# A change to a kernel

A Trainium2 kernel in raw Bass. Each change is traced through the code before it is run; then its result is given, and at the end why.

## The inputs

From the reference program:

~~~python
D_MODEL = 2048
BATCH = 1
SEQ = 256
DEPTH = 2
N_MIXERS = 2
N_META = 16
BLOCK = 128
WINDOW = 128
A_HEAD_DIM = 64
A_Q_HEADS = D_MODEL // A_HEAD_DIM
A_KV_HEADS = A_Q_HEADS // 8
A_GROUP = A_Q_HEADS // A_KV_HEADS
A_WIDTH = A_Q_HEADS * A_HEAD_DIM
A_KV_WIDTH = A_KV_HEADS * A_HEAD_DIM
A_IN = 2 * A_WIDTH + 2 * A_KV_WIDTH
B_HEAD_DIM = 128
B_HEADS = D_MODEL // B_HEAD_DIM
B_WIDTH = B_HEADS * B_HEAD_DIM
B_IN = 4 * B_WIDTH
B_PAD = BLOCK - N_META
N_BUCKETS = 32
MAX_DISTANCE = 128
N_A_LAYERS = (DEPTH + 1) // 2
N_B_LAYERS = DEPTH // 2
DEEPNORM_ALPHA = (2.0 * DEPTH) ** 0.25
DEEPNORM_BETA = (8.0 * DEPTH) ** -0.25
LN_EPS = 1e-5
NEG = -1e30
kernel_name = "hybrid_swa_sink_stickbreak_deepnorm"
_drawn_inputs = setup_inputs
def setup_inputs(seed: int = 0) -> dict:
    key = jax.random.key(seed)
    ks = jax.random.split(key, 10)
    f32 = jnp.float32
    nrm = jax.random.normal
    x = nrm(ks[0], (BATCH, SEQ, D_MODEL), f32)
    meta_tokens = nrm(ks[1], (N_META, D_MODEL), f32)
    rel_bias = 0.5 * nrm(ks[2], (N_BUCKETS, A_Q_HEADS), f32)
    w_in_a = nrm(ks[3], (N_A_LAYERS, D_MODEL, A_IN), f32) * D_MODEL ** -0.5
    sinks_a = 0.5 * nrm(ks[4], (N_A_LAYERS, A_Q_HEADS), f32)
    w_out_a = nrm(ks[5], (N_A_LAYERS, A_WIDTH, D_MODEL), f32) * (A_WIDTH ** -0.5 * DEEPNORM_BETA)
    w_in_b = nrm(ks[6], (N_B_LAYERS, D_MODEL, B_IN), f32) * D_MODEL ** -0.5
    w_out_b = nrm(ks[7], (N_B_LAYERS, B_WIDTH, D_MODEL), f32) * (B_WIDTH ** -0.5 * DEEPNORM_BETA)
    ln_g = 1.0 + 0.02 * nrm(ks[8], (DEPTH, D_MODEL), f32)
    ln_b = 0.02 * nrm(ks[9], (DEPTH, D_MODEL), f32)
    return {"x": x, "meta_tokens": meta_tokens, "rel_bias": rel_bias,
            "w_in_a": w_in_a, "sinks_a": sinks_a, "w_out_a": w_out_a,
            "w_in_b": w_in_b, "w_out_b": w_out_b, "ln_g": ln_g, "ln_b": ln_b}
def setup_inputs(seed=0):
    import zlib
    import numpy as np
    out = dict(_drawn_inputs(seed))
    spreads = {}
    factors = {'rel_bias': 3.276, 'sinks_a': 35.307}
    for name, (base, spread) in spreads.items():
        noise = np.random.default_rng([zlib.crc32(name.encode()), seed]).standard_normal(out[name].shape)
        drawn = base * np.exp(spread * noise) if base else spread * noise
        out[name] = __import__('jax').numpy.asarray(drawn.astype(out[name].dtype))
    for name, factor in factors.items():
        out[name] = (out[name] * factor).astype(out[name].dtype)
    return out
~~~

## The kernel

This version passes the check below. Parts that the changes do not touch are left out, as marked.

~~~python
import numpy as np
import concourse.bass as bass
from concourse import mybir
from contextlib import ExitStack
D = 2048
META = 16
SEQ = 256
T = META + SEQ
BLK = 128
KT = D // 128
HALF = KT // 2
CW = 256
# ... lines 13 to 34 left out
P_OUT_A = P_Q0 + 2 * A_ITERS
P_B = P_OUT_A + D // CW
B_ITERS = 8
P_OUT_B = P_B + 4 * B_ITERS
N_PAIRS = P_OUT_B + D // CW
N_CHUNKS = 2 * N_PAIRS
RAW_SLOTS = 2
SPLIT_SLOTS = 4
SPINS_0 = 16
WORK = 2 * 2 * D
RW = 512
QUARTER = KT // 4
ROW_ITERS = D // RW
def trunk(nc, xT, chunks, rel_bias, sinks, onehot, tab_mask, consts, ln_cols, ln_rows, table, out):
    f32, f32r = mybir.dt.float32, mybir.dt.float32r
    ALU, ACT, AX = mybir.AluOpType, mybir.ActivationFunctionType, mybir.AxisListType
    with ExitStack() as ctx:
# ... lines 52 to 55 left out
        raw = sb("raw", [128, RAW_SLOTS, HALF, CW])
        w_hi = sb("w_hi", [128, SPLIT_SLOTS, HALF, CW], f32r)
        w_lo = sb("w_lo", [128, SPLIT_SLOTS, HALF, CW], f32r)
        h = sb("h", [128, KT, T])
        x_hi = sb("x_hi", [128, KT, T], f32r)
        x_lo = sb("x_lo", [128, KT, T], f32r)
        og_hi = sb("og_hi", [128, KT, T], f32r)
        og_lo = sb("og_lo", [128, KT, T], f32r)
# ... lines 64 to 69 left out
        ln_gb = sb("ln_gb", [128, 2, KT])
# ... lines 71 to 74 left out
        k_hi_cur, k_lo_cur = og_hi[:, KT - 1, :], og_lo[:, KT - 1, :]
# ... lines 76 to 80 left out
        def carve(sizes):
            at, views = 0, {}
            for name, shape in sizes:
                n = int(np.prod(shape))
                v = work[:, at:at + n]
# ... lines 86 to 90 left out
                at += n
            assert at <= WORK, (at, WORK)
# ... lines 93 to 101 left out
        x_flat = [x.rearrange("p a b -> p (a b)") for x in (x_hi, x_lo)]
        ahead = [[x[:, n * HALF * T:n * HALF * T + HALF * CW].rearrange("p (k c) -> p k c", c=CW) for x in x_flat]
# ... lines 104 to 108 left out
        row_gb, scaled_r, stats_row = h_flat[0:2, 0:1024], h_flat[:, 1024:2048], h_flat[0:2, 2048:2176]
        stats = small.rearrange("p a b -> p (a b)")[:, 0:2]
        bank = [ctx.enter_context(nc.psum_tensor(f"bank{n}", [128, 512], f32)) for n in range(8)]
        acc = bank[0:2]
        scores = bank[2:4]
        pt_bank, tab_bank, o_a = bank[4:6], bank[6], bank[7]
        z_bank, o_b, v_turned = bank[2:4], bank[5].rearrange("p (a b) -> p a b", b=SEQ), bank[6]
        row_acc = [bank[2 * j:2 * j + 2] for j in range(ROW_ITERS)]
        last_acc = (bank[7], bank[4])
        k_acc_0 = bank[5:7]
        v_acc = bank[2:4]
        AHEAD = {(P_B - 1, 1): ahead[0], (P_B, 0): ahead[1]}
# ... lines 121 to 128 stand in the diff
                at = SLOTS.get((P, half), at)
            return w_hi[:, at, :, :], w_lo[:, at, :, :]
        def scores_at(i, c):
            if isinstance(i, int) and i == 0 and c >= 2:
                return bank[4 + c]
            return (bank[2], bank[3], bank[6], bank[2])[c]
        v_acc_0 = (bank[4], bank[7])
        spin_bank = bank[7]
        raw_loaded = [sem(f"raw_loaded{s}") for s in range(RAW_SLOTS)]
        hi_ready, lo_ready, half_used = sem("hi_ready"), sem("lo_ready"), sem("half_used")
        tile_full = [sem("tile_full0"), sem("tile_full1")]
        tile_free = [sem("tile_free0"), sem("tile_free1")]
# ... lines 141 to 165 left out
        quarter_used = sem("quarter_used")
# ... lines 167 to 178 left out
        kv_raw = raw.rearrange("p s k c -> p (s k c)").rearrange("p (k s c) -> p k s c", s=2, c=CW)
# ... lines 180 to 182 left out
        def kv_views(n):
            if n < len(KV_PARTS):
                lo, hi = KV_PARTS[n]
                return [(kv_raw[:, k, :, :],) + tuple(w[:, 0:2, k, :] for w in (w_hi, w_lo)) for k in range(lo, hi)]
            chunk, lo, hi = KV_1_PARTS[n - len(KV_PARTS)]
            return [(kv_1_raw[chunk][:, lo:hi, :], w_hi[:, chunk, lo:hi, :], w_lo[:, chunk, lo:hi, :])]
# ... lines 189 to 191 left out
        def _(sp):
            def load(n, slot):
                sp.dma_start(raw[:, slot, :, :].rearrange("p t c -> p (t c)"), chunks[n]) \
# ... lines 195 to 215 left out
            def store(j, c, ready, count):
                sp.wait_ge(ready, count)
                sp.dma_start(out[j * 128:(j + 1) * 128, c * 512:(c + 1) * 512],
                             f["r"][:, j, c * 512:(c + 1) * 512]).then_inc(stored, 16)
            for c in range(4):
                store(0, c, out_ready, c + 1)
            store(1, 2, out_ready, 5)
            store(1, 0, act_out, 1)
            store(1, 3, out_ready, 6)
            store(1, 1, act_out, 2)
            sp.wait_ge(stored, 16 * 8)
        @block.tensor
# ... lines 228 to 237 stand in the diff
                    for u, k in order:
                        kt = half * HALF + k
                        if early and (half, u, k) == (0, 1, 0):
                            early()
                        if late and (half, u, k) == (1, 0, 4):
                            late()
                        if kt == 0 and not banks:
                            pe.wait_ge(tile_free[u], P if free_at is None else free_at)
                        if x_from and u == 0 and kt in x_from[1]:
                            pe.wait_ge(x_from[0], x_from[1].index(kt) + 1)
                        whi, wlo = hi_part[:, k, :], lo_part[:, k, :]
                        part = slice(u * 128, u * 128 + 128)
                        if token_major:
                            o = acc[u][:, 0:CW]
                            terms = ((m_hi[:, kt, part], whi), (m_lo[:, kt, part], whi),
                                     (m_hi[:, kt, part], wlo))
                        else:
                            o = (banks or acc)[u][:, 0:cols.stop - cols.start]
                            terms = ((whi[:, part], m_hi[:, kt, cols]), (whi[:, part], m_lo[:, kt, cols]),
                                     (wlo[:, part], m_hi[:, kt, cols]))
                        for n, (l, r) in enumerate(terms):
                            last = mm(o, l, r, start=(kt == 0 and n == 0), stop=(kt == KT - 1 and n == 2))
                        if half == 0 and (u, k) == order[-1]:
                            last.then_inc(half_used, 1)
                        if kt == KT - 1:
                            last.then_inc(tile_full[u], 1)
                    if half == 0 and between:
                        between()
            ALL, SEQ_COLS = slice(0, T), slice(META, T)
# ... lines 267 to 270 left out
            def first_terms(chunk, u, k):
                kt = k + HALF * (chunk // 2)
                o = (acc, v_acc)[chunk % 2][u][:, 0:T]
                whi, wlo = (w[:, chunk, k, u * 128:u * 128 + 128] for w in (w_hi, w_lo))
                mm(o, whi, x_hi[:, kt, :], start=(kt == 0), stop=False)
                mm(o, whi, x_lo[:, kt, :], start=False, stop=False)
                return mm(o, wlo, x_hi[:, kt, :], start=False, stop=(kt == KT - 1))
# ... lines 278 to 280 left out
            def term_by_term(k):
                tiles = [(o[u][:, 0:T], w_hi[:, c, k, u * 128:u * 128 + 128], w_lo[:, c, k, u * 128:u * 128 + 128])
# ... lines 283 to 289 left out
                for o, whi, _ in tiles:
                    mm(o, whi, x_hi[:, k, :], start=(k == 0), stop=False)
                pe.wait_ge(x_lo_ready, part + 1)
                for o, whi, _ in tiles:
                    mm(o, whi, x_lo[:, k, :], start=False, stop=False)
                pe.wait_ge(kv_lo, k + 1)
                for o, _, wlo in tiles:
                    mm(o, wlo, x_hi[:, k, :], start=False, stop=False)
# ... lines 298 to 305 left out
            last.then_inc(half_used, 1)
            for k in range(HALF):
# ... lines 308 to 310 left out
                for u in range(2):
                    last = first_terms(2, u, k)
                    if k == HALF - 1:
                        last.then_inc(tile_full[u], 1)
            for u in range(2):
                for k in range(HALF):
# ... lines 317 to 319 left out
                    if (u, k) == (0, 0):
                        last.then_inc(half_used, 1)
                last.then_inc(tile_full[u], 1)
# ... lines 323 to 340 left out
            project(P_Q0, x_hi, x_lo, ALL, between=values_a, free_at=P_K + 1)
            def scores_of(i, u):
# ... lines 343 to 345 left out
                banks = [scores_at(i, 2 * u + h2) for h2 in range(2)]
                if not (isinstance(i, int) and i == 0):
                    pe.wait_ge(scores_read, 2 * (4 * i + u))
                elif u:
                    pe.wait_ge(tab_ready, 2)
                for rows, (lo, n), q_cut in ((128, (0, 272), slice(0, 128)), (128, (272, 144), slice(128, 256)),
                                             (16, (416, 16), slice(256, 272))):
                    for step, (q, k) in enumerate(((q_hi, k_hi_cur), (q_hi, k_lo_cur), (q_lo, k_hi_cur))):
                        for h2 in range(2):
                            part = slice(64 * h2, 64 * h2 + 64)
                            m = mm(banks[h2][0:rows, lo:lo + n], q[part, u, q_cut], k[part, 0:n],
# ... lines 357 to 359 left out
            def turn_a(i, pair):
                n = 2 * i + pair
                for b in range(2):
# ... lines 363 to 365 left out
                    if b == 0 and not (isinstance(n, int) and n == 0):
# ... lines 367 to 375 left out
            def value_a(i, pair):
# ... lines 377 to 379 left out
                if not (isinstance(n, int) and n == 0):
                    pe.wait_ge(o_read, n)
                pe.wait_ge(pt_copied, 2 * (n + 1))
                for step in range(3):
                    for b in range(2):
                        cols = slice(64 * b, 64 * b + 64)
                        x, o = a["pt"][:, b, :], o_a[cols, 0:T]
                        n, l, r = ((T, a["V_cur"][:, 0, cols], x[:, 0:PT_K1]),
                                   (144, a["V_cur"][:, 1, cols], x[:, PT_K1:PT_K2]),
                                   (16, a["VL_cur"][:, cols], x[:, PT_K2:SW]))[step]
# ... lines 390 to 392 left out
            project(P_Q0 + 1, x_hi, x_lo, ALL, early=lambda: scores_of(0, 0),
                    between=lambda: scores_of(0, 1))
            def body_a(i, last):
                Pg = P_Q0 + 2 * i
                project(Pg, x_hi, x_lo, ALL, between=lambda: turn_a(i - 1, 0))
# ... lines 398 to 401 left out
                project(Pg + 1, x_hi, x_lo, ALL, between=lambda: value_a(i - 1, 1))
# ... lines 403 to 410 left out
            project(P_OUT_A, og_hi, og_lo, ALL, x_from=(og_lo_ready, list(range(KT))), between=last_heads,
# ... lines 412 to 415 left out
            project(P_OUT_A + 1, og_hi, og_lo, ALL, between=shift_mean)
            with pe.Fori(1, 3) as j:
                for p in range(2):
                    project(P_OUT_A + 2 * j + p, og_hi, og_lo, ALL)
            project(P_B - 2, og_hi, og_lo, ALL)
# ... lines 421 to 428 left out
            project(P_B - 1, og_hi, og_lo, ALL)
            pe.wait_ge(c_summed, KT - 1)
            on_tokens(token_mean, ln["c_sum"], first=True)
            pe.wait_ge(tile_free[1], P_B)
            on_tokens(token_mean, h[:, KT - 1, :], last=True).then_inc(mean_ready, 1)
            pe.wait_ge(sq_summed, KT - 1)
            on_tokens(token_sq, ln["sq_sum"], first=True)
            pe.wait_ge(sq_ready, KT)
            on_tokens(token_sq, ln["sq"][:, 1, :], last=True).then_inc(mean_ready, 1)
            for n, rows in enumerate((ln["c_sum"], h[:, KT - 1, :])):
# ... lines 439 to 449 left out
            def scores_b(i):
                for u in range(2):
                    pe.wait_ge(tile_free[u], P_B + 4 * i + 2)
# ... lines 453 to 480 left out
            def turn_values(i):
                for u in range(2):
                    pe.wait_ge(tile_free[u], P_B + 4 * i + 3)
# ... lines 484 to 499 left out
            def queries_and_keys_0():
                for half in range(2):
                    for k in range(HALF):
                        kt = half * HALF + k
                        tiles = []
                        for pair in range(2):
                            hi_part, lo_part = split_views(P_B + pair, half)
                            cols, banks = ((SEQ_COLS, acc), (ALL, k_acc_0))[pair]
                            for u in range(2):
                                part = slice(u * 128, u * 128 + 128)
                                tiles.append((banks[u][:, 0:cols.stop - cols.start], hi_part[:, k, part],
                                              lo_part[:, k, part], x_hi[:, kt, cols], x_lo[:, kt, cols]))
                        if k == 0:
                            pe.wait_ge(lo_ready, 2 * (P_B + 1) + half - 3)
                        if kt == 0:
                            for u in range(2):
                                pe.wait_ge(tile_free[u], P_B)
                            pe.wait_ge(pt_copied, PT_A)
                            pe.wait_ge(x_hi_ready, X_A + 1)
                            for o, whi, wlo, xh, _ in tiles:
                                mm(o, whi, xh, start=True, stop=False)
                                mm(o, wlo, xh, start=False, stop=False)
                        pe.wait_ge(x_lo_ready, X_A + kt + 1)
                        for n, (o, whi, wlo, xh, xl) in enumerate(tiles):
                            if kt:
                                mm(o, whi, xh, start=False, stop=False)
                            last = mm(o, whi, xl, start=False, stop=False)
                            if kt:
                                last = mm(o, wlo, xh, start=False, stop=(kt == KT - 1))
                            if kt == KT - 1:
                                last.then_inc(tile_full[n % 2], 1)
                            if kt == HALF - 1 and n % 2:
                                last.then_inc(half_used, 1)
                            elif kt < HALF - 1 and n == 1:
                                last.then_inc(first_step, 1)
            def body_b(i):
                P = P_B + 4 * i
# ... lines 537 to 550 stand in the diff
                body_b(i)
            def residual_rows():
                pe.wait_ge(h_offset, KT)
                pe.wait_ge(o_read, O_A + KT)
                pe.wait_ge(pt_copied, PT_A + 2 * B_ITERS)
                for n in range(8):
                    j, tg = n // 4, n % 4
                    if n >= 6:
                        pe.wait_ge(r_ready, n - 5)
                    for q in range(4):
                        m = nc.tensor.transpose(bank[2 + n % 6][:, q * 128:(q + 1) * 128],
                                                h[:, 4 * tg + q, META + 128 * j:META + 128 * (j + 1)], ident[:])
                    m.then_inc(ht_ready, 1)
                pe.wait_ge(og_lo_ready, O_A + KT)
# ... lines 565 to 571 stand in the diff
                    for n, (m, w) in enumerate(terms):
                        last = mm(o[:, 0:cols.stop - cols.start], m[:, kt, part], w,
                                  start=(kt == 0 and n == 0), stop=(kt == KT - 1 and n == 2))
                return last
            def quarter_arrived(j, c):
                pe.wait_ge(lo_ready, 2 * P_OUT_B + 4 * j + c - 3)
            pe.wait_ge(og_lo_ready, O_A + HALF)
            for j in range(ROW_ITERS - 1):
                if j == 1:
                    pe.wait_ge(r_ready, 8)
                for c in range(4):
                    quarter_arrived(j, c)
                    for u in range(2):
                        if j == 0 and c == 0:
                            pe.wait_ge(tile_free[u], P_OUT_B)
                        last = row_quarter(row_acc[j][u], u, c, slice(0, RW))
                        if c == 3:
                            last.then_inc(tile_full[u], 1)
                        elif u == 1:
# ... lines 591 to 593 left out
            for c in range(4):
                quarter_arrived(ROW_ITERS - 1, c)
                last = row_quarter(row_acc[ROW_ITERS - 1][0], 0, c, slice(0, RW))
# ... lines 597 to 600 left out
                    last = row_quarter(last_acc[n], 1, c, slice(n * CW, (n + 1) * CW))
                last.then_inc(last_full, 1)
            pe.wait_ge(r_ready, 8)
            for c in range(2):
                pe.wait_ge(r_scaled, c + 1)
                mm(bank[2 + c][:], ident[:], scaled_r[:, c * 512:(c + 1) * 512], start=True, stop=False)
            pe.wait_ge(tile_free[0], P_OUT_B + 3)
            pe.wait_ge(stats_ready, 2)
            nc.tensor.transpose(acc[0][0:2, 0:128], stats, ident[:]).then_inc(stats_turned, 1)
            pe.wait_ge(row_gb_loaded, 16)
            pe.wait_ge(stats_copied, 1)
            for c in range(2):
# ... lines 613 to 620 stand in the diff
            if isinstance(P, int) and (P, half) in FREE:
                eng.wait_ge(*FREE[P, half])
            else:
                eng.wait_ge(half_used if half == 0 else tile_full[1], P - 1)
        def step_done(eng, n):
            if 2 * n >= HALF:
                eng.wait_ge(*((first_step, 2 * n - HALF + 3) if 2 * n < 2 * HALF - 2 else (half_used, P_B + 1)))
        @block.scalar
        def _(act):
            A = nc.scalar.activation
# ... lines 631 to 640 stand in the diff
                A(dst, src[u][:, cols], ACT.Copy, scale=scale).then_inc(tile_free[u], 1)
            def x_part(n):
                act.wait_ge(x_loaded[n], 16)
                cut = slice(*X_PARTS[n])
                A(x_hi[:, cut, :], h[:, cut, :], ACT.Copy).then_inc(x_hi_ready, 1)
            def guess_rstd(y, v, ready, at, done):
                act.wait_ge(ready, at)
                A(y, v, ACT.Ln).then_inc(rs_guess, 1)
                act.wait_ge(rs_guess, done + 1)
                A(y, y, ACT.Exp, scale=-0.5).then_inc(rs_guess, 1)
            def kv_part_hi(n):
                if n == 0:
                    return
                act.wait_ge(kv_loaded[n], 16)
                for r, h_part, _ in kv_views(n):
                    A(h_part, r, ACT.Copy).then_inc(kv_hi, 1)
# ... lines 657 to 660 left out
            split_hi(2, 0)
            for u in range(2):
                evac(P_K, u, a["kT"][:, u, :], slice(0, T))
            split_hi(2, 1)
            for u in range(2):
                evac(P_V, u, a["gate"][:, u, :], slice(0, T))
            split_hi(3, 0)
            act.wait_ge(setup_loaded, 16 * 5)
            flat = setup["consts"].rearrange("p a b -> p (a b)")
            for dst, lo, n in ((ident_r, 0, 128), (mask_r, 128, 256 + 2 * META), (neg_upper_r, 512, 128),
                               (neg_ones_r, 640, 128)):
                A(dst[:], flat[:, lo:lo + n], ACT.Copy).then_inc(consts_ready, 1)
            for u in range(2):
                act.wait_ge(vt_ready, u + 1)
                A(a["V"][:, :, u * 128:(u + 1) * 128],
                  pt_bank[u][:, 0:256].rearrange("p (a b) -> p a b", b=128), ACT.Copy).then_inc(v_copied, 1)
                A(a["VL"][0:16, u * 128:(u + 1) * 128], pt_bank[u][0:16, 256:384], ACT.Copy).then_inc(v_copied, 1)
            split_hi(3, 1)
            def queries(P, i, us=range(2)):
                if not (isinstance(i, int) and i == 0):
# ... lines 681 to 683 left out
            def queries_hi(i):
                act.wait_ge(tile_free[1], P_Q0 + 1 if isinstance(i, int) and i == 0 else P_Q0 + 2 * i)
                A(q_hi, a["q"], ACT.Copy).then_inc(q_hi_ready, 1)
            queries(P_Q0, 0)
            queries_hi(0)
            split_hi(4, 0)
            split_hi(4, 1)
            def exps(i, cs=range(4)):
                act.wait_ge(shift_step, 2 * (i + 1))
                for c in cs:
                    for s, (lo, n, rows) in enumerate(((0, 272, 128), (272, 144, 128), (416, 16, 16))):
                        col = 4 * s + c
                        t = a["t"][0:rows, c, lo:lo + n]
                        A(t, t, ACT.Exp, bias=neg_max[0:rows, col:col + 1],
                          accum_out=row_sum[0:rows, col:col + 1]).then_inc(probs_exp, 1)
                if 3 in cs:
                    A(sink_exp, sink_shift, ACT.Exp).then_inc(probs_exp, 1)
            def copies(i, pair):
                n = 2 * i + pair
                if not (isinstance(n, int) and n == 0):
                    act.wait_ge(pv_done, 2 * n)
                for b in range(2):
                    act.wait_ge(pt_ready, 2 * n + b + 1)
                    A(a["pt"][:, b, :], pt_bank[b][:, 0:SW], ACT.Copy).then_inc(pt_copied, 1)
            def gate_tanh(P, i):
                for u in range(2):
                    act.wait_ge(tile_full[u], P + 1)
                    if not (isinstance(i, int) and i == 0):
                        act.wait_ge(o_read, 2 * i)
                    A(a["gate"][:, u, :], acc[u][:, 0:T], ACT.Tanh, scale=0.5).then_inc(gate_exp, 1)
            def gated_hi(i, pair):
                act.wait_ge(o_read, 2 * i + pair + 1)
                A(og_hi[:, 2 * i + pair, :], a["og"], ACT.Copy).then_inc(og_hi_ready, 1)
            split_hi(5, 0)
# ... lines 718 to 722 left out
            split_hi(5, 1)
            def body_a(i, last):
                Pg = P_Q0 + 2 * i
                if isinstance(i, int) and i == 1:
                    copies(i - 1, 0)
                    split_hi(Pg + 2, 0)
                else:
                    split_hi(Pg + 2, 0)
# ... lines 731 to 733 left out
                split_hi(Pg + 2, 1)
                copies(i - 1, 1)
                exps(i)
                if not last:
                    split_hi(Pg + 3, 0)
                gated_hi(i - 1, 1)
                if last:
                    gate_tanh(Pg + 1, i)
                    split_hi(Pg + 3, 0)
                else:
                    queries(Pg + 1, i + 1)
                split_hi(Pg + 3, 1)
# ... lines 746 to 755 left out
            def square(t, u, ready, count):
                act.wait_ge(ready, count)
                if not (isinstance(t, int) and t + u < 2):
                    act.wait_ge(sq_summed, t + u - 1)
                A(ln["sq"][:, u, :], h[:, t + u, :], ACT.Square).then_inc(sq_ready, 1)
            split_hi(P_OUT_A + 2, 0)
            split_hi(P_OUT_A + 2, 1)
            act.wait_ge(mean_ready, 1)
            A(ln["shift"], bank[2][:, 0:T], ACT.Copy, scale=float(D // CW)).then_inc(shift_ready, 1)
            for u in range(2):
                square(0, u, c_ready, u + 1)
            for n in range(6):
                P = P_OUT_A + 1 + n
                split_hi(P + 2, 0)
                if P >= P_B - 3:
                    split_hi(P + 2, 1)
                for u in range(2):
                    square(2 + 2 * n, u, tile_free[u], P + 1)
                if P < P_B - 3:
                    split_hi(P + 2, 1)
            for half in range(2):
                split_hi(P_B + 1, half)
            for u in range(2):
                square(KT - 2, u, tile_free[u], P_B)
            guess_rstd(ln["rstd"], ln["var"], ln_step, 4, 0)
            def offset(n):
                for t in (2 * n, 2 * n + 1):
                    act.wait_ge(x_lo_ready, X_A + t + 1)
                    A(h[:, t, :], h[:, t, :], ACT.Identity, bias=ln_gb[:, 1, t:t + 1]).then_inc(h_offset, 1)
            for n in range(KT // 2):
                step_done(act, n)
# ... lines 787 to 808 stand in the diff
                        A(b["kT"][:, T:T + META], k_acc[u][:, SEQ:T], ACT.Copy)
# ... lines 810 to 820 stand in the diff
                    act.wait_ge(z_ready, 2 * i + n + 1)
                    A(w, z, ACT.Abs).then_inc(sp_abs, 1)
                for n, (z, w) in enumerate(parts):
                    act.wait_ge(sp_abs, 2 * i + n + 1)
                    A(w, w, ACT.Exp, scale=-1.0).then_inc(sp_exp, 1)
                for n, (z, w) in enumerate(parts):
                    act.wait_ge(sp_exp, 2 * i + n + 1)
                    A(w, w, ACT.Ln, bias=1.0).then_inc(sp_ln, 1)
                for u in range(2):
# ... lines 830 to 840 stand in the diff
                act.wait_ge(vtb_ready, 2 * i + 1)
# ... lines 842 to 855 stand in the diff
            body_b(0)
            with act.Fori(1, B_ITERS) as i:
                body_b(i)
            act.wait_ge(og_lo_ready, O_A + KT)
            act.dma_start(f["gb"], ln_rows.to_broadcast([128, 2, D])).then_inc(rows_loaded, 16)
            for n in range(8):
                j, tg = n // 4, n % 4
                act.wait_ge(ht_ready, n + 1)
                A(f["r"][:, j, tg * 512:(tg + 1) * 512], bank[2 + n % 6][:], ACT.Copy, scale=ALPHA) \
                    .then_inc(r_ready, 1)
            act.dma_start(row_gb, ln_rows[0, :, 0:1024]).then_inc(row_gb_loaded, 16)
            for j in range(ROW_ITERS - 1):
# ... lines 868 to 874 stand in the diff
            A(stats_row, acc[0][0:2, 0:128], ACT.Copy).then_inc(stats_copied, 1)
            act.wait_ge(fin_step, 10)
            for c in range(2):
                act.wait_ge(sums_ready, c + 1)
                A(f["r"][:, 1, c * 512:(c + 1) * 512], bank[2 + c][:], ACT.Identity, scale=bn_mv[:, 1, 2:3]) \
                    .then_inc(act_out, 1)
# ... lines 881 to 888 stand in the diff
                 .then_inc(lo_ready, 1)
            def x_rest(n):
                cut = slice(*X_PARTS[n])
                dve.wait_ge(x_hi_ready, n + 1)
                V.tensor_tensor(x_lo[:, cut, :], h[:, cut, :], x_hi[:, cut, :].bitcast(f32), ALU.subtract) \
                 .then_inc(x_lo_ready, 1)
            V.memset(small[:], 0.0).then_inc(sink_ready, 1)
            for n in range(2):
                V.memset(pt_bank[n][:, PT_M:SW], 0.0).then_inc(banks_cleared, 1)
            def kv_part_lo(n):
                dve.wait_ge(kv_loaded[n], 16)
                for m, (r, h_part, l_part) in enumerate(kv_views(n)):
# ... lines 901 to 914 left out
            split_lo(2, 0)
            split_lo(2, 1)
# ... lines 917 to 926 left out
            split_lo(3, 0)
            split_lo(3, 1)
            queries_lo(0)
            split_lo(4, 0)
# ... lines 931 to 933 left out
            def row_maxima(i):
                dve.wait_ge(bias_loaded, 80 * (i + 1))
                for c in range(4):
                    if c % 2 == 0 and not (isinstance(i, int) and i == 0):
# ... lines 938 to 968 left out
            def gated(P, i, pair):
                dve.wait_ge(pv_done, 4 * i + 2 * pair + 2)
                dve.wait_ge(tile_free[pair], P + 1)
                if pair or not (isinstance(i, int) and i == 0):
# ... lines 973 to 985 left out
            split_lo(4, 1)
            split_lo(5, 0)
            normalise(0)
            queries_lo(1)
            split_lo(5, 1)
            def body_a(i, last):
                Pg = P_Q0 + 2 * i
                split_lo(Pg + 2, 0)
# ... lines 994 to 997 left out
                split_lo(Pg + 2, 1)
                gated(Pg, i - 1, 1)
                normalise(i)
                if last:
                    gated_lo(i - 1, 1)
                    gates(Pg + 1, i)
                    split_lo(Pg + 3, 0)
                else:
                    split_lo(Pg + 3, 0)
                    gated_lo(i - 1, 1)
                split_lo(Pg + 3, 1)
# ... lines 1009 to 1017 left out
            def residual(P, u, t):
                dve.wait_ge(tile_full[u], P + 1)
# ... lines 1020 to 1034 left out
            def combined(P, u, t):
                dve.wait_ge(tile_full[u], P + 1)
                dve.wait_ge(prepared_rows, t - 1)
                V.tensor_tensor(h[:, t, :], h[:, t, :], acc[u][:, 0:T], ALU.add).then_inc(tile_free[u], 1)
            def out_a(P, t):
                if P >= P_B - 3:
                    split_lo(P + 2, 0)
                for u in range(2):
                    if u and P == P_B - 2:
                        split_lo(P_B, 1)
                    combined(P, u, t + u)
                    if u == 0 and P < P_B - 3:
                        split_lo(P + 2, 0)
                    if u and P == P_B - 3:
                        split_lo(P + 2, 1)
# ... lines 1050 to 1053 left out
                if P < P_B - 3:
                    split_lo(P + 2, 1)
# ... lines 1056 to 1063 left out
            split_lo(P_OUT_A + 2, 0)
            split_lo(P_OUT_A + 2, 1)
# ... lines 1066 to 1074 left out
            for half in range(2):
                split_lo(P_B + 1, half)
            combined(P_B - 1, 0, KT - 2)
            dve.wait_ge(tile_free[0], P_B)
            V.tensor_tensor(ln["c_sum"], ln["c_sum"], h[:, KT - 2, :], ALU.add).then_inc(c_summed, 1)
            squared(KT - 2, 0)
            combined(P_B - 1, 1, KT - 1)
            def newton(y, v, tmp, step, at):
                V.tensor_tensor(tmp, v, y, ALU.mult).then_inc(step, 1)
                dve.wait_ge(step, at + 1)
                V.scalar_tensor_tensor(tmp, tmp, -0.5, y, ALU.mult, ALU.mult).then_inc(step, 1)
                dve.wait_ge(step, at + 2)
                V.scalar_tensor_tensor(y, tmp, 1.5, y, ALU.add, ALU.mult).then_inc(step, 1)
                dve.wait_ge(step, at + 3)
# ... lines 1089 to 1105 left out
            def rest(n):
                step_done(dve, n)
                for t in (2 * n, 2 * n + 1):
                    dve.wait_ge(x_hi_ready, X_A + t + 1)
                    V.scalar_tensor_tensor(x_lo[:, t, :], h[:, t, :], ln_gb[:, 1, t:t + 1],
                                           x_hi[:, t, :].bitcast(f32), ALU.add, ALU.subtract).then_inc(x_lo_ready, 1)
            dve.wait_ge(ln_step, 4)
            dve.wait_ge(rs_guess, 2)
            newton(ln["rstd"], ln["var"], ln["tmp"], ln_step, 4)
            dve.wait_ge(mean_ready, 4)
            centre(0)
            dve.wait_ge(rstd_ready, 1)
            for n in range(KT // 2):
                scaled(n)
# ... lines 1120 to 1132 stand in the diff
                    dve.wait_ge(sp_ln, 2 * i + n + 1)
                    V.scalar_tensor_tensor(s, z, 0.0, w, ALU.max, ALU.add).then_inc(sp_ready, 1)
                for u in range(2):
                    dve.wait_ge(sp_hi_ready, 2 * i + u + 1)
                    V.tensor_tensor(sp_lo[:, B_HEADS[u]], b["sp"][:, B_HEADS[u]], sp_hi[:, B_HEADS[u]].bitcast(f32),
                                    ALU.subtract).then_inc(sp_lo_ready, 1)
                v_acc = v_acc_0 if isinstance(i, int) else acc
                for u in range(2):
                    dve.wait_ge(tile_full[u], P + 3)
                    if u:
# ... lines 1143 to 1154 stand in the diff
                     .then_inc(gateb_den, 1)
                    dve.wait_ge(gateb_den, 4 * i + 2 * u + 1)
                    V.reciprocal(b["gate"][:, u, :], b["gate"][:, u, :]).then_inc(gateb_den, 1)
# ... lines 1158 to 1166 stand in the diff
                    dve.wait_ge(og_lo_ready, O_A + 2 * i + u)
                    V.tensor_tensor(b["og"], o_b[:, u, :], b["gate"][:, u, :], ALU.mult).then_inc(o_read, 1)
                    dve.wait_ge(o_read, O_A + 2 * i + u + 1)
                    dve.wait_ge(og_hi_ready, O_A + 2 * i + u + 1)
                    V.tensor_tensor(og_lo[:, 2 * i + u, 0:SEQ], b["og"], og_hi[:, 2 * i + u, 0:SEQ].bitcast(f32),
                                    ALU.subtract).then_inc(og_lo_ready, 1)
            body_b(0)
            with dve.Fori(1, B_ITERS) as i:
                body_b(i)
            dve.wait_ge(r_ready, 8)
            def out_cols(u, j):
                r = f["r"][:, u, RW * j:RW * (j + 1)]
                dve.wait_ge(tile_full[u], P_OUT_B + j + 1)
# ... lines 1180 to 1182 left out
            for j in range(ROW_ITERS - 1):
                P = P_OUT_B + 2 * (j + 1)
                split_lo(P, 0)
                split_lo(P, 1)
                split_lo(P + 1, 0)
                for u in range(2):
                    out_cols(u, j)
                split_lo(P + 1, 1)
            def last_cols(u):
                groups = ((row_acc[ROW_ITERS - 1][0], RW),) if u == 0 else ((last_acc[0], CW), (last_acc[1], CW))
                for n, (o, width) in enumerate(groups):
                    r = f["r"][:, u, D - RW + CW * n:D - RW + CW * n + width]
# ... lines 1195 to 1239 left out
        def _(pool):
# ... lines 1241 to 1252 left out
            def stage(i, first):
# ... lines 1254 to 1263 left out
                def hankel(dst, at, rows, cols):
                    src = bass.AP(table, 4 * i * TAB + at, [[1, rows], [TAB, 4], [1, cols]])
# ... lines 1266 to 1286 left out
def backwards(ap):
    (p, n), (step, count) = ap.ap
    return bass.AP(ap.tensor, ap.offset + step * (count - 1), [[p, n], [-step, count]])
def both(ap, apart):
    (p, n), (step, count) = ap.ap
    return bass.AP(ap.tensor, ap.offset, [[p, n], [apart, 2], [step, count]])
def half_slot(P):
    if isinstance(P, int):
        return P % 2
    return P.guaranteed_mod_val % 2
def ln_gb_at(ln_gb, n, t):
    return ln_gb[:, n, t:t + 1] if isinstance(t, int) else ln_gb[:, n, bass.ds(t, 1)]
# ... lines 1299 to 1302 left out
def kernel(**inputs):
# ... lines 1304 to 1318 left out
    cols = [w_a[:, 2048:2304], w_a[:, 2304:2560], qa[:, 0:CW], qa[:, CW:2 * CW]]
    for i in range(8):
        cols.append(ga[:, i * CW:(i + 1) * CW])
        if i < 6:
            cols.append(qa[:, (i + 2) * CW:(i + 3) * CW])
    cols += [w_oa[feats][:, i * CW:(i + 1) * CW] for i in range(8)]
    for i in range(8):
        cols += [w_b[:, n * D + i * CW:n * D + (i + 1) * CW] for n in range(4)]
    halves = [c.reshape(2, HALF, 128, CW).transpose(0, 2, 1, 3) for c in cols]
# ... lines 1328 to 1330 left out
    rows = [w_ob[:, i * RW:(i + 1) * RW].reshape(4, QUARTER, 128, RW).transpose(0, 2, 1, 3) for i in range(ROW_ITERS)]
# ... lines 1332 to 1343 left out
    arrays = {
        "xT": np.concatenate([meta, x], 0).T.reshape(KT, 128, T).transpose(1, 0, 2),
# ... lines 1346 to 1351 left out
        "ln_cols": np.stack([g[0].reshape(KT, 128).T, bb[0].reshape(KT, 128).T], 1),
# ... lines 1353 to 1363 left out
~~~

## The check

Each version is built for the chip and then run in the instruction-level simulator with its race detector on. The run must end, and the outputs must be finite and agree with the reference within bounds. A version can fail by a data race, a semaphore race, a deadlock, NaN or inf, wrong values, a read of memory that it has not written, or a refusal by the build. The simulator fills memory that was never written with NaN and refuses most reads of bytes that still belong to an earlier tile.

## Change 1, to the kernel above

~~~diff
--- before.py
+++ after.py
@@ -121,8 +121,11 @@
         SLOTS = {(P_B, 1): 3, (P_B + 1, 0): 0, (P_B + 1, 1): 1}
         token_mean, token_sq = bank[3][:, 0:TOK], bank[5][:, 0:TOK]
         mean_rows, rstd_rows = bank[2][:, 0:T], bank[4][:, 0:T]
-        def split_views(P, half):
+        B_SLOTS = (2, 0, 3, 1)
+        def split_views(P, half, layer_b=False):
             at = 2 * half_slot(P) + half
+            if layer_b or isinstance(P, int) and P >= P_B + 2:
+                at = B_SLOTS[at]
             if isinstance(P, int):
                 if (P, half) in AHEAD:
                     return AHEAD[P, half]
@@ -228,10 +231,10 @@
         def _(pe):
             mm = nc.tensor.matmul
             def project(P, m_hi, m_lo, cols, x_from=None, between=None, token_major=False, late=None,
-                        banks=None, free_at=None, early=None):
+                        banks=None, free_at=None, early=None, layer_b=False):
                 for half in range(2):
                     pe.wait_ge(lo_ready, 2 * P + half - 3)
-                    hi_part, lo_part = split_views(P, half)
+                    hi_part, lo_part = split_views(P, half, layer_b)
                     order = [(u, k) for u in range(2) for k in range(HALF)]
                     if x_from and half:
                         order = [(u, k) for ks in (range(HALF - 2), range(HALF - 2, HALF)) for u in range(2) for k in ks]
@@ -537,14 +540,14 @@
                 if isinstance(i, int):
                     queries_and_keys_0()
                 else:
-                    project(P, x_hi, x_lo, SEQ_COLS)
-                    project(P + 1, x_hi, x_lo, ALL)
+                    project(P, x_hi, x_lo, SEQ_COLS, layer_b=True)
+                    project(P + 1, x_hi, x_lo, ALL, layer_b=True)
                 project(P + 2, x_hi, x_lo, ALL, between=lambda: scores_b(i),
-                        banks=v_acc_0 if isinstance(i, int) else None)
+                        banks=v_acc_0 if isinstance(i, int) else None, layer_b=True)
                 def mid():
                     tails(i)
                     turn_values(i)
-                project(P + 3, x_hi, x_lo, SEQ_COLS, between=mid)
+                project(P + 3, x_hi, x_lo, SEQ_COLS, between=mid, layer_b=True)
                 attend_b(i)
             body_b(0)
             with pe.Fori(1, B_ITERS) as i:
@@ -565,7 +568,7 @@
             def row_quarter(o, u, c, cols):
                 for k in range(QUARTER):
                     kt = QUARTER * c + k
-                    whi, wlo = (w[:, c].rearrange("p a b -> p (a b)")[:, k * RW + cols.start:k * RW + cols.stop]
+                    whi, wlo = (w[:, B_SLOTS[c]].rearrange("p a b -> p (a b)")[:, k * RW + cols.start:k * RW + cols.stop]
                                 for w in (w_hi, w_lo))
                     part = slice(u * 128, u * 128 + 128)
                     terms = ((og_hi, whi), (og_lo, whi), (og_hi, wlo))
@@ -613,8 +616,8 @@
                 mm(bank[2 + c][:], stats_row, row_gb[:, c * 512:(c + 1) * 512], start=False, stop=True) \
                     .then_inc(sums_ready, 1)
         FREE = {(P_B, 1): (tile_full[1], P_B - 2), (P_B + 1, 0): (half_used, P_B - 1),
-                (P_B + 1, 1): (tile_full[1], P_B - 1), (P_B + 2, 0): (half_used, P_B + 2),
-                (P_B + 2, 1): (tile_full[1], P_B + 2)}
+                (P_B + 1, 1): (tile_full[1], P_B - 1), (P_B + 2, 0): (half_used, P_B),
+                (P_B + 2, 1): (half_used, P_B + 2), (P_B + 3, 0): (tile_full[1], P_B + 2)}
         def wait_slot_free(eng, P, half):
             if isinstance(P, int) and (P, half) in AHEAD:
                 return
@@ -631,10 +634,10 @@
             for n, cut in enumerate(X_PARTS[:X_EARLY]):
                 act.dma_start(h[:, slice(*cut), :], xT[:, slice(*cut), :]).then_inc(x_loaded[n], 16)
             nc.scalar.preload_act_table_set("exp_and_others")
-            def split_hi(P, half):
+            def split_hi(P, half, layer_b=False):
                 act.wait_ge(raw_loaded[half], 16 * (P - 1))
                 wait_slot_free(act, P, half)
-                A(split_views(P, half)[0], raw[:, half, :, :], ACT.Copy).then_inc(hi_ready, 1)
+                A(split_views(P, half, layer_b)[0], raw[:, half, :, :], ACT.Copy).then_inc(hi_ready, 1)
             def evac(P, u, dst, cols, scale=1.0):
                 act.wait_ge(tile_full[u], P + 1)
                 src = v_acc if isinstance(P, int) and P == P_V else acc
@@ -787,22 +790,22 @@
                 for t in (2 * n, 2 * n + 1):
                     act.wait_ge(normed, t + 1)
                     A(x_hi[:, t, :], h[:, t, :], ACT.Identity, bias=ln_gb[:, 1, t:t + 1]).then_inc(x_hi_ready, 1)
-                if n == 5:
-                    split_hi(P_B + 2, 0)
-                elif n >= 2:
-                    offset(n - 2)
-            for n in (3, 6, 7):
+                if n in (2, 5):
+                    split_hi(P_B + 2, n // 3)
+                elif n > 2:
+                    offset((n - 3, n - 4)[n > 5])
+            for n in range(4, 8):
                 offset(n)
             def body_b(i):
                 P = P_B + 4 * i
                 k_acc = k_acc_0 if isinstance(i, int) else acc
                 if not isinstance(i, int):
-                    split_hi(P + 2, 0)
+                    split_hi(P + 2, 0, True)
                 for u in range(2):
                     evac(P, u, b["q"][:, u, :], slice(0, SEQ), B_SCALE)
                 if not isinstance(i, int):
-                    split_hi(P + 2, 1)
-                    split_hi(P + 3, 0)
+                    split_hi(P + 2, 1, True)
+                    split_hi(P + 3, 0, True)
                 for u in range(2):
                     act.wait_ge(tile_full[u], P + 2)
                     if u:
@@ -810,11 +813,10 @@
                     A(b["kT"][:, B_KEYS[u]] if u else b["kT"][:, 0:T], k_acc[u][:, 0:SEQ if u else T], ACT.Copy) \
                         .then_inc(tile_free[u], 1)
                 if isinstance(i, int):
-                    split_hi(P + 2, 1)
-                    split_hi(P + 3, 0)
+                    split_hi(P + 3, 0, True)
+                split_hi(P + 3, 1, True)
                 if not isinstance(i, int):
-                    split_hi(P + 3, 1)
-                    split_hi(P + 4, 0)
+                    split_hi(P + 4, 0, True)
                 parts = [(z_bank[u][:, 0:c.stop - c.start], b["w"][:, c]) for u, c in enumerate(B_HEADS)]
                 act.wait_ge(pv_done, PV_A + 2 * i)
                 for n, (z, w) in enumerate(parts):
@@ -830,11 +832,9 @@
                     act.wait_ge(sp_ready, 2 * i + u + 1)
                     A(sp_hi[:, B_HEADS[u]], b["sp"][:, B_HEADS[u]], ACT.Copy).then_inc(sp_hi_ready, 1)
                 if isinstance(i, int):
-                    split_hi(P + 3, 1)
-                    split_hi(P + 4, 0)
-                else:
-                    split_hi(P + 4, 1)
-                    split_hi(P + 5, 0)
+                    split_hi(P + 4, 0, True)
+                split_hi(P + 4, 1, True)
+                split_hi(P + 5, 0, True)
                 for n, (z, w) in enumerate(parts):
                     act.wait_ge(tail_ready, 2 * i + n + 1)
                     A(w, z, ACT.Exp).then_inc(pt_copied, 1)
@@ -842,14 +842,10 @@
                 A(b["V"].rearrange("p a b -> p (a b)"), v_turned[:], ACT.Copy).then_inc(vb_copied, 1)
                 act.wait_ge(vtb_ready, 2 * i + 2)
                 A(b["V_last"], bank[5][:, 0:128], ACT.Copy).then_inc(vb_copied, 1)
-                if isinstance(i, int):
-                    split_hi(P + 4, 1)
                 for u in range(2):
                     act.wait_ge(tile_full[u], P + 3 + 1)
                     A(b["gate"][:, u, :], acc[u][:, 0:SEQ], ACT.Exp, scale=-1.0).then_inc(gateb_exp, 1)
-                if isinstance(i, int):
-                    split_hi(P + 5, 0)
-                split_hi(P + 5, 1)
+                split_hi(P + 5, 1, True)
                 for u in range(2):
                     act.wait_ge(o_read, O_A + 2 * i + u + 1)
                     A(og_hi[:, 2 * i + u, 0:SEQ], b["og"], ACT.Copy).then_inc(og_hi_ready, 1)
@@ -868,7 +864,7 @@
                 for c in range(4):
                     act.wait_ge(raw_loaded[c % 2], 16 * (P_OUT_B + 2 * j + c // 2 + 1))
                     act.wait_ge(*((quarter_used, 3 * j + c + 1) if c < 3 else (tile_full[1], P_OUT_B + j + 1)))
-                    A(w_hi[:, c, :, :], raw[:, c % 2, :, :], ACT.Copy).then_inc(hi_ready, 1)
+                    A(w_hi[:, B_SLOTS[c], :, :], raw[:, c % 2, :, :], ACT.Copy).then_inc(hi_ready, 1)
             for u in range(2):
                 guess_rstd(bn_mv[:, u, 2:3], bn_mv[:, u, 1:2], fin_step, 5 * u + 2, 2 * u + 2)
             act.wait_ge(stats_turned, 1)
@@ -881,8 +877,8 @@
         @block.vector
         def _(dve):
             V = nc.vector
-            def split_lo(P, half):
-                hi_part, lo_part = split_views(P, half)
+            def split_lo(P, half, layer_b=False):
+                hi_part, lo_part = split_views(P, half, layer_b)
                 dve.wait_ge(raw_loaded[half], 16 * (P - 1))
                 dve.wait_ge(hi_ready, 2 * P + half - 3)
                 V.tensor_tensor(lo_part, raw[:, half, :, :], hi_part.bitcast(f32), ALU.subtract) \
@@ -1120,13 +1116,17 @@
                 if n + 1 < KT // 2:
                     centre(n + 1)
                 rest(n)
-                if n == KT // 2 - 2:
+                if n == KT // 2 - 3:
                     split_lo(P_B + 2, 0)
             def body_b(i):
                 P = P_B + 4 * i
-                ahead = ((3, 1), (4, 0))
-                for p, half in ((2, 1), (3, 0)) if isinstance(i, int) else ((2, 0), (2, 1), (3, 0)) + ahead:
-                    split_lo(P + p, half)
+                if not isinstance(i, int):
+                    split_lo(P + 2, 0, True)
+                split_lo(P + 2, 1, True)
+                split_lo(P + 3, 0, True)
+                split_lo(P + 3, 1, True)
+                if not isinstance(i, int):
+                    split_lo(P + 4, 0, True)
                 parts = [(z_bank[u][:, 0:c.stop - c.start], b["w"][:, c], b["sp"][:, c]) for u, c in enumerate(B_HEADS)]
                 dve.wait_ge(pt_copied, PT_A + 2 * i)
                 for n, (z, w, s) in enumerate(parts):
@@ -1143,12 +1143,10 @@
                         V.tensor_copy(b["vT"][:, T:T + META], v_acc[u][:, SEQ:T])
                     V.tensor_copy(b["vT"][:, B_KEYS[u]] if u else b["vT"][:, 0:T], v_acc[u][:, 0:SEQ if u else T]) \
                         .then_inc(tile_free[u], 1)
-                if isinstance(i, int):
-                    for p, half in ahead:
-                        split_lo(P + p, half)
-                split_lo(P + 4, 1)
-                if not isinstance(i, int):
-                    split_lo(P + 5, 0)
+                    if u == 0 and isinstance(i, int):
+                        split_lo(P + 4, 0, True)
+                split_lo(P + 4, 1, True)
+                split_lo(P + 5, 0, True)
                 for u in range(2):
                     dve.wait_ge(gateb_exp, 2 * i + u + 1)
                     V.tensor_scalar(b["gate"][:, u, :], b["gate"][:, u, :], 1.0, None, ALU.add) \
@@ -1158,9 +1156,7 @@
                     dve.wait_ge(gateb_den, 4 * i + 2 * u + 2)
                     V.tensor_tensor(b["gate"][:, u, :], acc[u][:, 0:SEQ], b["gate"][:, u, :], ALU.mult) \
                      .then_inc(tile_free[u], 1)
-                if isinstance(i, int):
-                    split_lo(P + 5, 0)
-                split_lo(P + 5, 1)
+                split_lo(P + 5, 1, True)
                 for u in range(2):
                     dve.wait_ge(pv_done, PV_A + 2 * i + u + 1)
                     dve.wait_ge(tile_free[u], P + 4)
~~~

### Trace

1. Hunks in order.
- `split_views`: a new `B_SLOTS = (2, 0, 3, 1)` remaps slots of `w_hi`/`w_lo` for layer B, or for an int `P >= P_B + 2`.
- `project` and PE `body_b`: they pass `layer_b=True`.
- `row_quarter`: reads `w[:, B_SLOTS[c]]`.
- `FREE`: three entries, on `half_used` and `tile_full[1]`.
- ACT `split_hi`: takes the flag. The LN loop splits at n = 2 and 5, and `offset` moves.
- ACT `body_b`: splits regrouped. The row loop writes `w_hi[:, B_SLOTS[c]]`.
- DVE `split_lo`: takes the flag. The early split moves from n = 6 to n = 5.
- DVE `body_b`: splits regrouped, one of them inside the value loop.

2. Numbers. The host list `cols` has 4 + 8 + 6 = 18 entries before `w_oa`, so P_OUT_A = 18, P_B = 26 and P_OUT_B = 58. P_B is even. With `at = 2 * half_slot(P) + half`, layer B gives (even,0) slot 2, (even,1) slot 0, (odd,0) slot 3, (odd,1) slot 1. That is a permutation of four slots, so no index is out of bounds. A register P uses `guaranteed_mod_val % 2`, a Python int, so the tuple lookup is legal.

3. Do writers and readers agree on a slot? (28,h) is split without the flag, but 28 >= P_B + 2 maps it. `project(P + 2, ..., layer_b=True)` reads the same slots 2 and 0. (26,0) stays in `AHEAD`, while (26,1), (27,0), (27,1) stay in 3, 0, 1 through `SLOTS`. `queries_and_keys_0` reads them through the same function. The loop's `project` calls all carry the flag, and so do all splits in `body_b`. Trip i = 7 has P = 54 and fills 58 and 59 by B_SLOTS, and `row_quarter` reads quarters 0..3 there. Later rows use `split_lo(P, ...)` with int P of 60 or more, and ACT writes `w_hi[:, B_SLOTS[c]]`. These match.

4. Is each slot free at its first new write? A standard project leaves `half_used` at P+1 and `tile_full[1]` at P+1. `queries_and_keys_0` adds two to each: 27, 28.
- (28,0) goes to slot 2. Its last holder is (25,0), since (25,1) and (26,0) are in `ahead` and `SLOTS` puts (26,1), (27,0), (27,1) in 3, 0, 1. The wait `half_used >= 26` is reached by the last first-half matmul of project 25. Matmuls complete in program order, so every read of slot 2 is finished.
- (28,1) goes to slot 0, held by (27,0). The wait `half_used >= 28` is the increment at kt = 7, n = 3, which closes it.
- (29,0) goes to slot 3, held by (26,1). Waiting `tile_full[1] >= 28` means n = 3 at kt = 15, after tiles n = 0, 1.
- (29,1) goes to slot 1, held by (27,1). The default `tile_full[1], P - 1` = 28 covers it.
- (30,0) to slot 2 waits for `half_used >= 29`, project 28's first half. (30,1) to slot 0 waits for `tile_full[1] >= 29`. (31,0) to slot 3 waits for 30 on `half_used`, and (31,1) to slot 1 for 30 on `tile_full[1]`.

5. Is `w_lo` covered, given that `split_lo` has no slot wait? It waits for `hi_ready >= 2 * P + half - 3`, incremented by ACT after `wait_slot_free`. That transfers the PE ordering, provided the ACT order is sequential.

6. Order of the counted splits. ACT: n = 2 gives n // 3 = 0 and n = 5 gives 1, so (28,0), (28,1). Then body 0 does (29,0), (29,1), (30,0), (30,1), (31,0), (31,1). A loop trip does P+2 halves 0, 1; P+3 halves 0, 1; P+4 halves 0, 1; P+5 halves 0, 1. DVE: (28,0) at n = 5, then (28,1), (29,0), (29,1), (30,0) after the u = 0 value copy, (30,1), (31,0), (31,1). The loop has the same full sequence. No chunk is doubled or skipped, so the counts hold.

7. Are all offsets done, once each? n = 3, 4 give offset 0, 1; n = 6, 7 select `n - 4`, giving 2, 3; `range(4, 8)` gives the rest. That is 0..7 in order, 16 increments of `h_offset`, which `residual_rows` awaits. Each waits for `x_lo_ready`, so DVE's read of `h` comes first.

8. Can the LN section deadlock? At n = 2 ACT needs `raw_loaded[0]` for pair 28, whose slot was released by `split_lo(P_B + 1, 0)` before this section. `half_used >= 26` is already past. The SP load lines are left out.
At n = 5 ACT waits for `half_used >= 28`, so PE must finish kt = 7. PE needs `x_lo_ready` through t = 7, from DVE `rest(3)`, which needs x_hi through t = 7 from ACT n = 3. `rest(3)` comes before any new DVE split. `lo_ready` for (27,0) and `tile_free >= 26` are earlier. PE therefore reaches 28 without ACT n = 6, and the circle does not close.
DVE at n = 5 waits for hi (28,0), done at ACT n = 2. Its `rest(5)` needs x_hi 10 and 11, issued before ACT's split. `step_done` at n = 4, 5, 6 wants `first_step` 3, 5, 7, and PE reaches these with x up to kt = 6. No block remains.

9. Body 0, the moved splits. ACT does evac q, the kT copies, (29,0), (29,1). Raw slot 1 for (29,1) needs DVE's lo (28,1), first in DVE's body and already backed by hi from n = 5. DVE needs hi (29,1) before `sp_ln`, and ACT gives it before the Abs. PE's `scores_b` needs `tile_free` 28 from the kT copies, which precede these splits.
After `sp_hi`, ACT takes (30,0) with `half_used` 29, met since scores follow project 28's first half. Then (30,1) needs `tile_full[1]` 29: project 28's second half needs only lo (28,1).
Next (31,0), now ahead of `tail_ready`: it needs `half_used` 30, project 29's first half. That needs `tile_free[0]` and `tile_free[1]` at 29, from DVE's value copies. Between them DVE waits for hi (30,0), which ACT issued before (30,1). So DVE passes, the second copy frees acc, and PE advances. The raw slot 0 reload needs lo (30,0), the same DVE instruction. This chain is acyclic.

10. Tail of body 0. `project(P + 3)` needs lo (29,0), (29,1), both done before sp. `tails` needs `sp_lo`, issued before the value copies. ACT's (31,1) follows the gate Exp and waits for `tile_full[1]` 30, the count the gate already needed; its raw slot needs lo (30,1), before DVE's gate waits. DVE's (31,0) has its hi before ACT's tail Exps, so it does not starve the gate.

11. Middle trip i = 3, P = 38. (40,0) to slot 2 waits for `half_used` 39 from project 38; (41,0) to slot 3 waits for 40, and project 39 needs the q evacs, issued before it. (42,0) waits for 41, ahead of the scores. DVE's lo (42,0) before sp matches ACT's hi (42,0) before the Abs. This trip keeps the former order.

12. Rows. Slot B_SLOTS[c] for row j+1 waits for `quarter_used` 3j+c+1, or `tile_full[1]` for c = 3, which is the use of the same slot in row j. The permutation is common to both sides.

13. PSUM and scratch. No bank changes, and no wait on a bank is removed. Banks 4 and 7 are first written by project 28 after PE has waited for all 16 x_lo, hence after `scaled`. Whether a left-out line uses weight slot 2 as scratch during the norm cannot be read; the printed lines show no such use.

14. Weighing. The riskiest new access is ACT's write of (28,0) into slot 2 at n = 2, closed by `(P_B + 2, 0): (half_used, P_B)` together with `AHEAD`. The riskiest wait is (31,0) before the tail Exps, closed by hi (30,0) preceding it. No fault was found, so the forecast is that the version passes.

Verdict before the run: it passes the check (chance of passing: 88 in 100).

### Result

The version passed the check. It also gave the right result on a Trainium2 chip.

## Why change 1 passed

A near version failed with a data race:

~~~text
RaceCondition: Single-core race (core 0)
READ(w_hi) without proper synchronization with prior op WRITE(w_hi) which is Activation instruction #574, but this READ is only synchronized with Activation instructions through #565.
Prior Instruction I-4425 : ACT Activation wait:S[quarter_used]>=2 out=[dt.float32r@w_hi_set+2048:[[8192, 128], [1, 2048]]] in=[dt.float32@raw_set+2048:[[4096, 128], [1, 2048]], 0, 1, 0] func=ActivationFunctionType.Copy  update:S[hi_ready]++1
[cut]
~~~

From that version to this one:

~~~diff
--- before.py
+++ after.py
@@ -865,5 +865,5 @@
                     act.wait_ge(raw_loaded[c % 2], 16 * (P_OUT_B + 2 * j + c // 2 + 1))
                     act.wait_ge(*((quarter_used, 3 * j + c + 1) if c < 3 else (tile_full[1], P_OUT_B + j + 1)))
-                    A(w_hi[:, c, :, :], raw[:, c % 2, :, :], ACT.Copy).then_inc(hi_ready, 1)
+                    A(w_hi[:, B_SLOTS[c], :, :], raw[:, c % 2, :, :], ACT.Copy).then_inc(hi_ready, 1)
             for u in range(2):
                 guess_rstd(bn_mv[:, u, 2:3], bn_mv[:, u, 1:2], fin_step, 5 * u + 2, 2 * u + 2)
~~~

The easiest place to break was the row section at the end. `B_SLOTS = (2, 0, 3, 1)` moves the first row's quarters: trip i = 7 of `body_b` fills them through `split_views`, and `row_quarter` reads `w[:, B_SLOTS[c]]`. For later rows ACT does not use `split_views`. It writes slots directly, so `A(w_hi[:, B_SLOTS[c], :, :], ...)` must carry the same map.

The rule comes from the code. `quarter_used` at 3j + c + 1 (c < 3) says only that PE has finished row j up to and including quarter c, so the one slot it newly frees is the slot that holds quarter c.

The near version kept `w_hi[:, c, :, :]` there. Its message shows the write at `quarter_used>=2`, hence j = 0, c = 1, with output at `w_hi_set+2048`. A slot is 8 * 256 = 2048 elements, so this is slot 1, which is `B_SLOTS[3]`. Quarter 3 of row 0 was not yet guarded as used. The conflicting read is cut from the message; it is likely PE's `row_quarter` for c = 3, whose `lo_ready` wait concerns the old contents. With the map, c = 1 goes to slot 0, which quarter 1 has just left.

The other reordered splits hold through the `FREE` entries and, from (29,1) on, through the default waits of `wait_slot_free`. For example, (28,0) enters slot 2 after `half_used` 26, the first half of project 25.

The trace in hindsight. The forecast was right. Steps 3 and 12 decided it: they match the row writer, `split_lo` and `row_quarter` under one permutation and tie each reuse to the same quarter's wait, exactly what the near version lacked.

Step 9 has one false phrase: "the second copy frees acc". In body 0, `v_acc = v_acc_0 if isinstance(i, int) else acc`, so the value copies read banks 4 and 7. They raise `tile_free` to 29, for which project 29 waits; the chain still holds. Step 3 is also loose in saying that (28,h) is split without the flag: DVE splits (28,1) in `body_b` with `split_lo(P + 2, 1, True)`. The slot is the same either way.

The pass settles, for the simulated run, the doubts left by unprinted lines: the SP loads in step 8, the `tails` waits in step 10 and scratch use of slot 2 in step 13. The chip run separately gave the right result.

To carry over. When a change permutes buffer slots, list every place that indexes the buffer directly instead of through the shared helper, and check that each wait before a write frees the slot that the new index names.
